# A change to a kernel

A Trainium2 kernel in raw Bass. Each change is traced through the code before it is run; then its result is given, and at the end why.

## The inputs

From the reference program:

~~~python
D_MODEL = 1024
BATCH = 1
SEQ = 512
DEPTH = 1
HEAD_DIM = 64
FOX_HEADS = 8
NSA_HEADS = 8
NSA_KV_HEADS = 2
CMP_BLOCK = 32
CMP_STRIDE = 16
CMP_HIDDEN = 256
SLC_BLOCK = 64
SLC_TOPK = 16
WINDOW = 512
Q_BLOCK = 128
N_GROUPS = 4
EXPERTS_PER_GROUP = 4
N_EXPERTS = N_GROUPS * EXPERTS_PER_GROUP
TOP_K_IN_GROUP = 2
D_EXPERT = 512
RMS_EPS = 1e-6
NEG_INF = -1e30
FORCE_SCORE = 1e4
FOX_W = FOX_HEADS * HEAD_DIM
NSA_W = NSA_HEADS * HEAD_DIM
NSA_KV_W = NSA_KV_HEADS * HEAD_DIM
IN_COLS = (FOX_W, FOX_W, FOX_W, FOX_HEADS,
           NSA_W, NSA_KV_W, NSA_KV_W, NSA_KV_W, NSA_KV_W, NSA_KV_W, NSA_KV_W, 3 * NSA_HEADS,
           D_MODEL, D_MODEL)
D_IN = sum(IN_COLS)
GRID_W = 64
EPS = 1e-6
NEG_INF_2 = -1e30
NA_HEADS = 8
NA_HEAD_DIM = 64
NA_WIN_H = 8
NA_WIN_W = 16
NA_QBLOCK_W = 16
NA_BAND_W = NA_QBLOCK_W + NA_WIN_W
NA_WIDTH = NA_HEADS * NA_HEAD_DIM
MLA_HEADS = 8
MLA_QK_NOPE = 64
MLA_QK_ROPE = 32
MLA_V_DIM = 64
MLA_Q_LORA = 256
MLA_KV_LORA = 128
MLA_QBLOCK = 128
def setup_inputs(seed=0):
    out = dict(first_inputs(seed))
    for name, value in second_inputs(seed + 1).items():
        if name != "x":
            out[name + "_2"] = value
    return out
def setup_inputs(seed=0):
    import zlib
    import numpy as np
    out = dict(_drawn_inputs(seed))
    spreads = {}
    factors = {'fox_q_g': 8.0,
     'fox_k_g': 4.316,
     'nsa_q_g': 8.0,
     'nsa_k_g': 7.517,
     'cmp_k_pos': 2.889,
     'b_group': 2.86,
     'b_router': 8.0,
     'mla_q_norm_g_2': 2.893,
     'ffn2_post_g_2': 3.368}
    for name, (base, spread) in spreads.items():
        noise = np.random.default_rng([zlib.crc32(name.encode()), seed]).standard_normal(out[name].shape)
        drawn = base * np.exp(spread * noise) if base else spread * noise
        out[name] = __import__('jax').numpy.asarray(drawn.astype(out[name].dtype))
    for name, factor in factors.items():
        out[name] = (out[name] * factor).astype(out[name].dtype)
    return out
~~~

## The kernel

This version passes the check below. Parts that the changes do not touch are left out, as marked.

~~~python
import numpy as np
P = 128
T, D = 512, 1024
NT = T // P
KD = D // P
H, DH = 8, 64
NE, NG, EPG, FE = 16, 4, 4, 512
NSLOT_BLOCKS = (2 * T + NE * (P - 1)) // P
F = 2816
NF = F // P
NCMP = 31
NEG = -1e30
STATIC = NE - 1
LAG = 2
CONSTS = {}
def _place(name, width):
    CONSTS[name] = (sum(w for _, w in CONSTS.values()), width)
for _name, _width in (("ident", P), ("flip", P), ("ones_upper", 896), ("dist", T), ("diag_mask", P),
                      ("cmp_dist", NT * NCMP), ("cmp_valid", 1), ("tri16", 256), ("iota_block", 8), ("slot_of", 16), ("over_of", 16),
# ... lines 20 to 25 stand in the diff
    tab = {}
    tab["ident"] = np.eye(P)
    tab["flip"] = np.eye(P)[::-1]
    tab["ones_upper"] = (p <= np.arange(896)[None] - 384)
    off = np.arange(T)[None] - 384 - p
# ... lines 31 to 46 left out
        tab[name] = fn(ang).astype(f).reshape(NT, P, 16).transpose(1, 0, 2).reshape(P, -1)
    masks = []
    for c0, band in ((0, 0), (16, 8), (48, 32)):
        col = c0 + np.arange(16)
        start = np.clip(col - 8, 0, 48)
        key = band + np.arange(32)
        ok = (key[None] >= start[:, None]) & (key[None] < start[:, None] + 16)
# ... lines 54 to 60 stand in the diff
    units, through = [], []
    own = [0]
    def unit(pieces, sem=None, value=None):
        if len(pieces) == 1:
            at, width, src = pieces[0]
# ... lines 66 to 115 left out
AT_COMPRESS, AT_MIX, AT_OUT, AT_FFN1 = 12, 16, 28, 32
# ... lines 117 to 120 left out
RAW = 2
JOBS = ([("ga", j) for j in range(8)] + [("fu", j) for j in range(8)] + [("gb", j) for j in range(8)]
# ... lines 123 to 125 left out
def fill_plan():
    items = [x for job in JOBS[:24] for x in job_items(job)]
    plan, at = [], 0
# ... lines 129 to 136 left out
def build_blocks(nc, w, out):
# ... lines 138 to 140 left out
    ALU, ACT, AX = mybir.AluOpType, mybir.ActivationFunctionType, mybir.AxisListType
    ds = bass.ds
    def sb(name, shape, dt=f32):
        return nc.alloc_sbuf_tensor(name, shape, dt)
    def view(ap, dims, off=0):
        return bass.AP(tensor=ap.tensor, offset=ap.offset + off, ap=[ap.ap[0]] + dims)
    const = sb("const", [P, NCONST])
# ... lines 148 to 150 left out
    isml = sb("isml", [P, 64], i32)
    sums = sb("sums", [P, 8])
    nmax = sb("nmax", [P, 8])
# ... lines 154 to 158 left out
    X_AT, H_AT, G_AT, RAW_AT, HT_AT, A_AT = 0, 4096, 8192, 10240, 22528, 30720
    LO_AT, HI_AT, AR = RAW_AT + 4096, RAW_AT + 8192, 17808
    areas = []
    for name, at, end in (("xarea", X_AT, H_AT), ("harea", H_AT, G_AT), ("garea", G_AT, RAW_AT), ("warea", RAW_AT, HT_AT),
                          ("tarea", HT_AT, A_AT), ("arena", A_AT, A_AT + AR)):
# ... lines 164 to 179 left out
    def whole(at, *shape):
        return area(at, shape, 0)
    def part(at, *shape):
        return area(at, shape, 1)
    def carve(at, *shape):
        return whole(A_AT + at, *shape)
    arena = areas[-1][2]
    xres, hn, gain = whole(X_AT, NT, D), whole(H_AT, NT, D), whole(G_AT, 2, D)
# ... lines 188 to 192 left out
    def c_(name):
        at, width = CONSTS[name]
        return const[:, at:at + width]
    ident, flip, upper, dist, diag_mask = (c_(n) for n in ("ident", "flip", "ones_upper", "dist", "diag_mask"))
    one_col = upper[:, 895:896]
    qT, kT, vf = carve(0, 4, T), carve(2048, 4, T), carve(4096, NT, 512)
    nqT, kkT = carve(6144, 4, T), carve(8192, 4, T)
# ... lines 200 to 206 stand in the diff
    blk_hi = [part(A_AT + 13440 + 1024 * k, 16, 62) for k in range(2)]
    blk_lo = [part(A_AT + 15488 + 1024 * k, 16, 62) for k in range(2)]
    hid = whole(X_AT + 2048, 2, 256)[0:62]
    hidc = whole(X_AT + 2560, 2, 2, 62)
    kcn = whole(X_AT + 2816, 2 * P)[0:NCMP]
    kcs, kcs_sq = whole(X_AT + 3072, P)[0:NCMP], whole(X_AT + 3200, P)[0:NCMP]
    PT = whole(H_AT, 2, 4, T)
    PB, tab, cumT = whole(X_AT, 4, T), whole(X_AT + 2048, 4, T), carve(13440 + 3 * T, T)
# ... lines 215 to 220 left out
    gates = small[:, 72:168]
    gcol = small[:, 168:172]
    posT = small[:, 172:204]
# ... lines 224 to 230 stand in the diff
    hid_hi, hid_lo = part(A_AT, HALF, T), part(A_AT + HALF * T, HALF, T)
    sgb = carve(2 * HALF * T, 2, T)
    qT2, kT2, Vband = carve(0, 4, T), carve(2048, 4, T), carve(4096, 4, 1024)
    v2, PB2 = carve(8192, NT, 512), carve(8192, 4, T)
# ... lines 235 to 242 left out
    cT_hi, cT_lo = part(HT_AT + 4 * T, 3, T), part(HT_AT + KD * T + 4 * T, 3, T)
    PBm, zero_tab = carve(10240, 4, T), carve(12288, T)
    qz, kf = carve(12800, NT, 768), whole(H_AT, NT, 768)
    ropes = whole(H_AT + 3072, 4, 256)
# ... lines 247 to 257 stand in the diff
        blk_ready blk_high blk_low cmp_psum gelu_done hidt_psum hidc_ready cmp2_psum kcn_ready kcn_psum kct_ready
# ... lines 259 to 266 stand in the diff
    s = {n: nc.alloc_semaphore(n) for n in names}
    units, through = weight_units(w)
    moe_in = [s[f"moe{i}"] for i in range(12)]
    raw_in = [s[f"raw{i}"] for i in range(RAW)]
    def moe_unit(b, i):
        if isinstance(b, int):
            count = 6 if b else 4
            if i >= count:
                b, i = b + 1, i - count
            n = 6 * b - 2 + i if b else i
            if b < STATIC:
                return n, n % 12, n // 12 + 1
        elif i >= 6:
            b, i = b + 1, i - 6
        return 6 * b - 2 + i, 6 + i, b - 7
    def moe_high(b, i):
# ... lines 283 to 285 left out
        if not (isinstance(n, int) and n < 2):
            act.wait_ge(s["moe_done"], n - 1)
        act.activation(w_hi[:, parity, :], moe_raw[slot], ACT.Copy).then_inc(s["moe_hi"], 1)
    def moe_low(b, i):
        dve, parity = nc.vector, i % 2
        n, slot, _ = moe_unit(b, i)
        dve.wait_ge(s["moe_hi"], n + 1)
        dve.tensor_tensor(w_lo[:, parity, :], moe_raw[slot], w_hi[:, parity, :].bitcast(f32), ALU.subtract)\
            .then_inc(s["moe_lo"], 1)
    def unit_through(eng, u, i=0):
        sem, value = through[u]
        eng.wait_ge(s[sem], i + value)
    def split_high(u, i=0):
        act = nc.scalar
        act.wait_ge(raw_in[u % RAW], 32 * (u // RAW + 1) + (i * 16))
        if u >= 2:
            unit_through(act, u - 2, i)
        act.activation(w_hi[:, u % 2, :], raw[:, u % RAW, :], ACT.Copy).then_inc(s["split_hi"], 1)
# ... lines 304 to 316 left out
    def make_phase(name):
# ... lines 318 to 322 left out
        for pair in range(len(heads) // 2):
            kind = heads[2 * pair][0]
# ... lines 325 to 328 left out
            for br in branches:
# ... lines 330 to 333 left out
                for i in range(NT):
                    for e_, h in enumerate(both):
# ... lines 336 to 338 left out
                        if kind in ("fox", "nsa") and br != "cmp":
# ... lines 340 to 342 left out
                            st.update(lhsT=q_of[:, P * i:P * i + P], rhs=k_of[:, 0:n], keys=n, mask=kind == "fox",
                                      blocks=[(P * j, P) for j in range(i + 1)])
# ... lines 345 to 347 left out
                        elif br == "cmp":
                            st.update(lhsT=half(nqT, h)[:, h // 2, P * i:P * i + P], rhs=half(kcT, h)[:, kv, :], keys=NCMP,
                                      blocks=[(0, NCMP)], rows=NCMP, table=c_("cmp_dist"), shift=NCMP * i,
# ... lines 351 to 357 left out
                        else:
                            st.update(lhsT=qTm[0:96, h, P * i:P * i + P], rhs=kTm[0:96, h, :], keys=T, table=zero_tab,
                                      blocks=[(P * j, P) for j in range(NT)])
# ... lines 361 to 381 left out
        return dict(name=name, units=units, steps=steps, groups=groups, pb={"first": PB, "na": PB2, "mla": PBm}[name],
                    tab={"first": [tab[:, k, :] for k in range(4)], "na": tab2, "mla": None}[name], n_pairs=len(heads) // 2)
# ... lines 384 to 386 left out
        ph.update(n0=n_steps, u0=n_units, p0=n_pairs)
# ... lines 388 to 402 left out
    def attend_pe(pe, ph, table=None, fill=None):
        steps, units, n0, u0 = ph["steps"], ph["units"], ph["n0"], ph["u0"]
# ... lines 405 to 451 left out
    def attend_dve(dve, ph, evac, table=None, fill=None):
        steps, n0 = ph["steps"], ph["n0"]
# ... lines 454 to 488 left out
    def attend_act(act, ph, evac, table=None, fill=None, split=None):
        steps, n0, u0 = ph["steps"], ph["n0"], ph["u0"]
# ... lines 491 to 494 left out
        for d in range(rounds + LAG):
# ... lines 496 to 500 left out
            for m in range(2 * (d - LAG), 2 * (d - LAG) + 2):
                if 0 <= m:
                    st = steps[m]
                    u = u0 + st["u"]
                    act.wait_ge(s["pt_psum"], n0 + m + 1)
# ... lines 506 to 511 left out
            for m in range(2 * d, 2 * d + 2):
                if m < len(steps):
                    st = steps[m]
                    act.wait_ge(s["scored"], n0 + m + 1)
                    if n0 + m >= 8:
                        act.wait_ge(s["recd"], n0 + m - 7)
                    k = (n0 + m) % 8
                    p = ph["pb"][:, (n0 + m) % 4, 0:st["keys"]]
                    nc.scalar.activation(p, p, ACT.Exp, bias=nmax[:, k:k + 1], scale=-1.0,
                                         accum_out=sums[:, k:k + 1]).then_inc(s["expd"], 1)
# ... lines 522 to 526 left out
    def attend_pool(pool, ph):
        steps, n0 = ph["steps"], ph["n0"]
        for m, st in enumerate(steps):
            pool.wait_ge(s["recd"], n0 + m + 1)
# ... lines 531 to 538 left out
    def fill_unit(job):
        kind, j = job
        per, at = {"ga": (2, AT_MIX), "fu": (4, AT_MIX + 4), "gb": (2, AT_MIX + 6), "nu": (4, AT_MIX + 10)}[kind]
        return at + j // per
    def fill_bank(job):
        kind, j = job
# ... lines 545 to 549 left out
    assert ENDS[("ga", 4)] > 4 * NT + LAG - 1
    def free_tab(eng, ph, g):
        if g >= 4:
            eng.wait_ge(s["scored"], ph["n0"] + ph["groups"][g - 4]["end"])
# ... lines 554 to 560 stand in the diff
        def _(sp):
            def piece(u, at, src):
                k, cols = src.shape[1], src.shape[2]
                return raw[:, u % RAW, at:at + k * cols].rearrange("p (c n) -> p c n", c=k)
            def feed(u):
                if u >= RAW:
                    sp.wait_ge(s["split_lo"], u - RAW + 1)
                for at, width, src in units[u]:
                    k, cols = src.shape[1], src.shape[2]
                    if width == 288 and cols == 8:
                        dst = raw[:, u % RAW, 0:k * width].rearrange("p (c n) -> p c n", c=k)[:, :, at:at + cols]
                    else:
                        dst = raw[:, u % RAW, at:at + k * width].rearrange("p (c n) -> p c n", c=k)[:, :, 0:cols]
# ... lines 574 to 590 stand in the diff
            for u in range(AT_OUT + 2, AT_FFN1):
                feed(u)
            def expert_unit(b, i, e):
                n, slot, _ = moe_unit(b, i)
                name, h = (("w_gate", i) if i < 2 else ("w_up", i - 2) if i < 4 else ("w_down", i - 4))
                if isinstance(n, int) and n >= 12 and b < STATIC:
                    sp.wait_ge(s["moe_lo"], n - 11)
                elif not isinstance(n, int):
                    sp.wait_ge(s["moe_lo"], n - 5)
# ... lines 600 to 606 left out
            for i in range(4):
                if i == 0:
                    sp.wait_ge(s["pv_psum"], len(first["units"]))
                if i == 3:
                    sp.wait_ge(s["mixed"], 16)
                expert_unit(0, i, 0)
            for b in range(1, STATIC):
                for i in range(6):
                    n = moe_unit(b, i)[0]
# ... lines 616 to 629 stand in the diff
                    expert_unit(b, i, e)
                before = expert(b - 1)
                for i in range(4, 6):
                    expert_unit(b, i, before)
            final = expert(last)
            for i in range(2):
                n, slot, _ = moe_unit(last + 1, i)
                sp.wait_ge(s["moe_lo"], 6 * last + i)
# ... lines 638 to 644 stand in the diff
                    sp.wait_ge(s["split_lo"], i + (u - RAW + 1))
                    for k in range(2):
# ... lines 647 to 652 stand in the diff
                        gate_up_unit(3 + q, 4 * i)
# ... lines 654 to 660 stand in the diff
            ffn_half(0, "ffn2", AT_FFN2)
            ffn_half(1, "ffn2", AT_FFN2)
            for t in range(NT):
                sp.wait_ge(s["res_ready"], 4 * 4 + t + 1)
                sp.dma_start(out[0, t * P:(t + 1) * P, :], xres[:, t, :]).then_inc(s["out_dma"], 16)
            sp.wait_ge(s["out_dma"], 16 * NT)
        @block.gpsimd
        def _(pool):
            steps_done = counter()
            def chained(ins):
                steps_done[0] += 1
                ins.then_inc(s["pool_step"], 1)
                pool.wait_ge(s["pool_step"], steps_done[0])
            gains = ["norm_mix_g", "norm_ffn_g", "ffn1_pre_g_2", "ffn1_post_g_2", "mix_pre_g_2", "mix_post_g_2",
                     "ffn2_pre_g_2", "ffn2_post_g_2"]
            def load_gain(k):
                if k >= 2:
                    pool.wait_ge(s["gain_used"], k - 1)
# ... lines 679 to 685 stand in the diff
            for k, name in enumerate(("cmp_k_pos", "cmp_v_pos")):
                pool.dma_start(pos_raw[16 * k:16 * k + 16, :], w[name][0].rearrange("(c two) d -> c (two d)", two=2))\
                    .then_inc(s["pos_in"], 16)
            pool.dma_start(forget, w["b_forget"].partition_broadcast(P)[:, 0, :]).then_inc(s["misc_in"], 16)
            pool.dma_start(small[:, 526:526 + 4], w["b_group"].partition_broadcast(P)[:, 0, :]).then_inc(s["misc_in"], 16)
            pool.dma_start(small[:, 530:530 + 16], w["b_router"].partition_broadcast(P)[:, 0, :]).then_inc(s["misc_in"], 16)
            for k, name in enumerate(("cmp_k_w2", "cmp_v_w2")):
                pool.dma_start(cmp_w2[:, k, :, :], w[name][0].rearrange("(c p) d -> p c d", p=P)).then_inc(s["misc_in"], 16)
            pool.dma_start(small[:, 600:856], w["mla_q_norm_g_2"].partition_broadcast(P)[:, 0, :]).then_inc(s["misc_in"], 16)
            pool.dma_start(small[:, 856:984], w["mla_kv_norm_g_2"].partition_broadcast(P)[:, 0, :]).then_inc(s["misc_in"], 16)
            for k, name in enumerate(("na_out_norm_g_2", "mla_out_norm_g_2")):
                pool.dma_start(small[:, 984 + 4 * k:988 + 4 * k], w[name].rearrange("a (c p) -> p (a c)", p=P))\
                    .then_inc(s["misc_in"], 16)
# ... lines 699 to 701 left out
            for g, last in enumerate((4, 8, 16, 24)):
                pool.wait_ge(s["z_evac"], last)
# ... lines 704 to 708 left out
                    chained(nc.gpsimd.tensor_tensor(sq[:, :, 0:P], zc[:, :, 256:384], zc[:, :, 256:384], ALU.mult))
                    nc.gpsimd.tensor_tensor(sq[:, :, P:2 * P], zd[:, :, 0:P], zd[:, :, 0:P], ALU.mult)\
                        .then_inc(s["sq_done"], 1)
# ... lines 712 to 746 stand in the diff
            nc.gpsimd.memset(rpbs[0:120, :], 0.0).then_inc(s["rpb_zero"], 1)
            pool.wait_ge(s["rpb_zero"], 1)
            pool.dma_start(rpbs[0:120, 16:47], w["na_rpb_2"][0].rearrange("h a b -> (h a) b")).then_inc(s["rpb_in"], 16)
# ... lines 750 to 769 left out
        def _(pe):
            def to_features(k, ready=None):
                for t in range(NT):
                    pe.wait_ge(s["hn_ready"], 4 * k + t + 1)
# ... lines 774 to 778 left out
            pe.wait_ge(s["const_in"], 16)
            to_features(0)
            pe.wait_ge(s["hT_low_ready"], 8)
            pe.wait_ge(s["pos_in"], 32)
# ... lines 783 to 867 left out
            def fill_chunk(job, c):
                kind, j = job
                n, u, bank = JOBS.index(job), fill_unit(job), ps[fill_bank(job)]
                chunks_, width = (8, 256) if kind in ("ga", "gb") else (4, 512)
# ... lines 872 to 917 left out
            pe.wait_ge(s["res_ready"], 4)
# ... lines 919 to 925 left out
            mm.then_inc(s["route_psum"], 1)
            pe.wait_ge(s["chosen"], 1)
            ones = upper[:, 768:896]
            for j in range(NT):
                mm = nc.tensor.matmul(ps[2][:, 0:16], ones, rt[:, 16 * j:16 * j + 16], start=j == 0, stop=j == NT - 1)
            mm.then_inc(s["route_psum"], 1)
            nc.tensor.matmul(ps[1][:, 0:64], upper[:, 384:512], rt[:, 0:64], start=True, stop=False)
            for j in range(NT - 1):
# ... lines 934 to 939 stand in the diff
                    for c in range(4):
                        mm = nc.tensor.transpose(ps[2 + h_][:, P * c:P * c + P], view(Xb, [[KD, P]], 4 * h_ + c), ident)
                    mm.then_inc(s["xtr_psum"], 1)
            def gate_up(b):
                pe.wait_ge(s["xt_low"], 2 * b + 2)
                for i in range(4):
                    n = moe_unit(b, i)[0]
                    pe.wait_ge(s["moe_lo"], n + 1)
# ... lines 948 to 951 left out
                    mm.then_inc(s["moe_done"], 1)
            def hidden_features(b):
                pe.wait_ge(s["hb_ready"], b + 1)
                for c in range(4):
                    mm = nc.tensor.transpose(ps[6][:, P * c:P * c + P], view(hb, [[4, P]], c), ident)
                mm.then_inc(s["htr_psum"], 1)
# ... lines 958 to 964 stand in the diff
                    pe.wait_ge(s["moe_lo"], n + 1)
                    for c in (2 * i, 2 * i + 1):
                        for hf in range(2):
                            at = 1024 * (c % 2) + 512 * hf
                            mm = products(ps[4 + hf], HT_hi[:, c, :], HT_lo[:, c, :], w_hi[:, i % 2, at:at + 512],
                                          w_lo[:, i % 2, at:at + 512], c == 0, c == 3)
                    mm.then_inc(s["moe_done"], 1)
# ... lines 972 to 978 left out
            for b in range(STATIC):
                expert_round(b)
            pe.wait_ge(s["routed"], 1)
            last = last_block(pe)
# ... lines 983 to 989 stand in the diff
                evac = 24 * (g // 2) + 8 * (g % 2)
                u0 = (AT_FFN1, AT_FFN1 + UNITS, AT_FFN2, AT_FFN2 + UNITS)[g]
                def gate_up_unit(v, i=0):
                    u = u0 + v
                    pe.wait_ge(s["split_lo"], i + (u + 1))
                    if v >= 2:
                        pe.wait_ge(s["ff_hid"], i + (base + v - 1))
                    elif g % 2:
                        pe.wait_ge(s["f_evac"], evac - 8 + 2 * v + 2)
                    for k in range(2):
                        for c in range(KD):
                            mm = products(ps[2 * (v % 2) + k], *weights(u, 1024 * k + P * c, P),
                                          hT_hi[:, c, :], hT_lo[:, c, :], c == 0, c == KD - 1)
                    mm.then_inc(s["unit_done"], 1)
                for v in range(3):
                    gate_up_unit(v)
                with pe.Fori(0, 2) as i:
                    for q in range(4):
                        gate_up_unit(3 + q, 4 * i)
                for j in range(0, HALF, 2):
                    u = u0 + HALF + j // 2
                    n = min(2, HALF - j)
                    pe.wait_ge(s["split_lo"], u + 1)
                    if j == 0 and g % 2:
                        pe.wait_ge(s["f_evac"], evac)
                    if j > 0:
                        pe.wait_ge(s["ff_hid"], base + HALF)
                    else:
                        pe.wait_ge(s["ff_hid"], base + HALF - 1)
                    for m in (4, 5, 6, 7, 0, 1, 2, 3) if j == 0 else range(8):
                        t, hf = divmod(m, 2)
                        if j == 0 and m == 0:
                            pe.wait_ge(s["ff_hid"], base + HALF)
                        for c in range(j, j + n):
                            col = 512 * (n * hf + c - j)
                            mm = products(ps[m], hid_hi[:, c, P * t:P * t + P], hid_lo[:, c, P * t:P * t + P],
                                          *weights(u, col, 512), c == 0, c == HALF - 1)
                        if j + n == HALF:
                            mm.then_inc(s["fd_psum"], 1)
                    if j + n < HALF:
                        mm.then_inc(s["unit_done"], 1)
# ... lines 1031 to 1136 left out
        def _(act):
            steps_done, roots = counter(), counter()
            def chained(ins):
                steps_done[0] += 1
                ins.then_inc(s["act_step"], 1)
                act.wait_ge(s["act_step"], steps_done[0])
# ... lines 1143 to 1204 left out
            def fox_table(g):
# ... lines 1206 to 1209 left out
                nc.scalar.activation(tab[:, g % 4, :], ps[7], ACT.Copy).then_inc(s["fox_tab"], 1)
# ... lines 1211 to 1228 left out
            def fill(m):
                for job, end in ENDS.items():
                    kind, j = job
                    if end == m - 1 and kind in ("ga", "gb"):
                        act.wait_ge(s["fill_psum"], JOBS.index(job) + 1)
# ... lines 1234 to 1239 left out
            for j in range(8):
                act.wait_ge(s["mix_sum"], j + 1)
                nc.scalar.activation(hT_hi[:, j, :], mixtmp[:, j % 2, :], ACT.Copy).then_inc(s["mix_high"], 1)
# ... lines 1243 to 1248 left out
            act.wait_ge(s["exp_in"], 1)
            nc.scalar.activation(rt[:, 1024:1044], rt[:, 1024:1044], ACT.Exp).then_inc(s["exp_out"], 1)
            def slot_high(b):
                for h_ in range(2):
                    act.wait_ge(s["xtr_psum"], 2 * b + (h_ + 1))
                    nc.scalar.activation(XT_hi[:, 4 * h_:4 * h_ + 4, :], ps[2 + h_].rearrange("p (c q) -> p c q", c=4),
                                         ACT.Copy).then_inc(s["xt_ready"], 1)
            def y_high(b, done):
# ... lines 1257 to 1263 stand in the diff
                moe_high(b, 2)
                moe_high(b, 3)
                act.wait_ge(s["moe_done"], n0 + 2)
                if not zero:
                    act.wait_ge(s["hb_ready"], b)
                nc.scalar.activation(sg, ps[0], ACT.Silu).then_inc(s["silu_done"], 1)
# ... lines 1270 to 1275 left out
                act.wait_ge(s["htr_psum"], b + 1)
                nc.scalar.activation(HT_hi, ps[6].rearrange("p (c q) -> p c q", c=4), ACT.Copy).then_inc(s["hts_ready"], 1)
# ... lines 1278 to 1285 left out
            act.wait_ge(s["routed"], 1)
            last = last_block(act)
# ... lines 1288 to 1294 left out
            def ffn_half(g):
                base = HALF * g
                u0 = (AT_FFN1, AT_FFN1 + UNITS, AT_FFN2, AT_FFN2 + UNITS)[g]
                def chunk(v, i=0):
                    unit_through(act, u0 + v, i)
                    if v >= 2:
                        act.wait_ge(s["ff_hid"], i + (base + v - 1))
                    nc.scalar.activation(sgb[:, v % 2, :], ps[2 * (v % 2)], ACT.Silu).then_inc(s["ff_silu"], 1)
                    split_high(u0 + v + 2, i)
                    act.wait_ge(s["gated"], i + (base + v + 1))
                    at = hid_hi[:, v, :] if isinstance(i, int) else hid_hi[:, ds(i + v, 1), :].rearrange("p a q -> p (a q)")
                    nc.scalar.activation(at, sgb[:, v % 2, :], ACT.Copy).then_inc(s["hid_high"], 1)
                for v in range(3):
                    chunk(v)
                with act.Fori(0, 2) as i:
                    for q in range(4):
                        chunk(3 + q, 4 * i)
                for v in range(HALF + 2, UNITS):
                    split_high(u0 + v)
                if g < 3:
                    split_high(u0 + UNITS)
                if g % 2 == 0:
                    for m in range(8):
                        t, hf = divmod(m, 2)
                        act.wait_ge(s["fd_psum"], 8 * g + m + 1)
                        nc.scalar.activation(hn[:, t, 512 * hf:512 * hf + 512], ps[m], ACT.Copy).then_inc(s["f_evac"], 1)
                    split_high(u0 + UNITS + 1)
# ... lines 1322 to 1377 left out
        def _(dve):
            steps_done, roots, gains_used, norms = counter(), counter(), counter(), counter()
            V = nc.vector
            def chained(ins):
                steps_done[0] += 1
                ins.then_inc(s["dve_step"], 1)
                dve.wait_ge(s["dve_step"], steps_done[0])
# ... lines 1385 to 1623 left out
            V.tensor_tensor(rt[:, 0:64], M[0], M[1], ALU.add).then_inc(s["chosen"], 1)
            gd = rt[:, 1024:1040].rearrange("p (t n) -> p t n", t=R)
            chained(V.tensor_tensor(gd, logits[:, :, 0:4], bc(top_g, 4), ALU.subtract))
            V.tensor_tensor(rt[:, 1040:1044], top2, top1, ALU.subtract).then_inc(s["exp_in"], 1)
            dve.wait_ge(s["exp_out"], 1)
            den, wts = rt[:, 1044:1048], rt[:, 1048:1056]
# ... lines 1630 to 1636 left out
            dve.wait_ge(s["route_psum"], 2)
            count, nov, off, over = rt[:, 448:464], rt[:, 464:480], rt[:, 480:496], rt[:, 496:512]
# ... lines 1639 to 1648 left out
            dve.wait_ge(s["route_psum"], 3)
            slot, beyond = rt[:, 800:864], rt[:, 944:1008]
            rank, by_tok = ps[1][:, 0:64].rearrange("p (t e) -> p t e", t=R), "p (t e) -> p t e"
            chained(V.scalar_tensor_tensor(out=beyond.rearrange(by_tok, t=R), in0=rank, scalar=float(P),
                                           in1=view(over, [[0, R], [1, 16]]), op0=ALU.is_gt, op1=ALU.mult))
            chained(V.tensor_tensor(slot.rearrange(by_tok, t=R), rank, view(c_("slot_of"), [[0, R], [1, 16]]), ALU.add))
            chained(V.tensor_tensor(slot, slot, beyond, ALU.add))
            pos = rt[:, 864:872]
# ... lines 1657 to 1663 stand in the diff
            eb = rt[:, 1600:1610]
            chained(V.tensor_reduce(eb[:, 2:10], cmp_, AX.X, ALU.add))
# ... lines 1666 to 1684 stand in the diff
                for i in (2, 3, 4):
                    moe_low(b, i)
                dve.wait_ge(s["silu_done"], b + 1)
                dve.wait_ge(s["moe_done"], n0 + 4)
                V.tensor_tensor(hb, ps[1], sg, ALU.mult).then_inc(s["hb_ready"], 1)
                if not zero:
                    moe_low(b, 5)
                slot_low(b + 1)
                if not zero:
                    moe_low(b, 6)
                moe_low(b, 5 if zero else 7)
# ... lines 1696 to 1719 stand in the diff
            norm_rows()
            free_gain(12)
            split_low(AT_FFN1 + 1)
            low_features(2)
            def ffn_half(g):
                base = HALF * g
                u0 = (AT_FFN1, AT_FFN1 + UNITS, AT_FFN2, AT_FFN2 + UNITS)[g]
                def chunk(v, i=0):
                    dve.wait_ge(s["ff_silu"], i + (base + v + 1))
                    V.tensor_tensor(sgb[:, v % 2, :], ps[2 * (v % 2) + 1], sgb[:, v % 2, :], ALU.mult).then_inc(s["gated"], 1)
                    split_low(u0 + v + 2, i)
                    dve.wait_ge(s["hid_high"], i + (base + v + 1))
                    lo, hi = (a[:, v, :] if isinstance(i, int) else a[:, ds(i + v, 1), :].rearrange("p a q -> p (a q)")
                              for a in (hid_lo, hid_hi))
                    V.tensor_tensor(lo, sgb[:, v % 2, :], hi.bitcast(f32), ALU.subtract).then_inc(s["ff_hid"], 1)
                for v in range(3):
                    chunk(v)
                with dve.Fori(0, 2) as i:
                    for q in range(4):
                        chunk(3 + q, 4 * i)
                for v in range(HALF + 2, UNITS):
                    split_low(u0 + v)
                if g % 2 == 0:
                    split_low(u0 + UNITS)
                    split_low(u0 + UNITS + 1)
                else:
                    for m in range(8):
                        t, hf = divmod(m, 2)
                        part = hn[:, t, 512 * hf:512 * hf + 512]
                        dve.wait_ge(s["fd_psum"], 8 * g + m + 1)
                        V.tensor_tensor(part, ps[m], part, ALU.add).then_inc(s["f_evac"], 1)
                    if g == 1:
                        split_low(u0 + UNITS)
# ... lines 1753 to 1774 left out
            V.memset(nmax[:, 0:1], 0.0).then_inc(s["cn_ready"], 1)
# ... lines 1776 to 1856 left out
def kernel(**inputs):
# ... lines 1858 to 1864 left out
    w["consts"] = nc.dram_tensor("in_consts", arrays["in_consts"].shape, _mybir.dt.float32, kind="ExternalInput").ap()
# ... lines 1866 to 1873 left out
~~~

## The check

Each version is built for the chip and then run in the instruction-level simulator with its race detector on. The run must end, and the outputs must be finite and agree with the reference within bounds. A version can fail by a data race, a semaphore race, a deadlock, NaN or inf, wrong values, a read of memory that it has not written, or a refusal by the build. The simulator fills memory that was never written with NaN and refuses most reads of bytes that still belong to an earlier tile.

## Change 1, to the kernel above

~~~diff
--- before.py
+++ after.py
@@ -20,6 +20,9 @@
                       ("iota4", 4), ("cos", NT * 16), ("sin", NT * 16), ("na_mask", 3 * 256)):
     _place(_name, _width)
 NCONST = sum(w for _, w in CONSTS.values())
+NB1 = NSLOT_BLOCKS + 1
+LISTS = dict(bound=(0, NB1), block=(NB1, NB1), row=(2 * NB1, P), assigned=(2 * NB1 + P, 8))
+NLIST = 2 * NB1 + P + 8
 def shape_constants():
     f = np.float32
     p = np.arange(P)[:, None]
@@ -54,7 +57,11 @@
         m = np.where(ok, 0.0, NEG)
         masks.append(np.broadcast_to(m[None, :, None, :], (8, 16, 8, 32)).reshape(P, 256))
     tab["na_mask"] = np.concatenate(masks, axis=1)
-    return np.concatenate([np.asarray(tab[n], f).reshape(P, w) for n, (_, w) in CONSTS.items()], axis=1)
+    j = np.arange(8)
+    lists = [np.broadcast_to(P * np.arange(NB1)[None], (P, NB1)), np.broadcast_to(1.0 + np.arange(NB1)[None], (P, NB1)),
+             np.broadcast_to(np.arange(P)[None] - float(P), (P, P)), 2 * (P * (j % 4)[None] + p) + j[None] // 4 + 1.0]
+    return np.concatenate([np.asarray(tab[n], f).reshape(P, w) for n, (_, w) in CONSTS.items()]
+                          + [np.asarray(a, f) for a in lists], axis=1)
 def weight_units(w):
     def chunks(m, c0, c1, lo, hi):
         return m[c0 * P:c1 * P, lo:hi].rearrange("(c p) n -> p c n", p=P)
@@ -200,7 +207,6 @@
     zc, zd = carve(10240, NT, 512), carve(12288, NT, 288)
     zs = [carve(13440, NT, 512), carve(15488, NT, 512), whole(X_AT, NT, 512)]
     pos_raw = carve(15488, P)[0:32]
-    zeros = carve(17536, 256)
     zk, sq = hn[:, 0:2, :].rearrange("p a b -> p (a b)").rearrange("p (t n) -> p t n", t=NT), \
         hn[:, 2:4, :].rearrange("p a b -> p (a b)").rearrange("p (t n) -> p t n", t=NT)
     blk = whole(X_AT, 2, 16 * 62)
@@ -224,7 +230,13 @@
     kcT = small[:, 208:270].rearrange("p (g n) -> p g n", g=2)
     vcmp = small[0:NCMP, 270:398]
     pos_turned = small[:, 400:432]
-    Xb, Yb, Yg, rt = carve(0, D), carve(6144, D), carve(7168, 4, D), carve(15360, 2048)
+    Xb, Yb, rt = carve(0, D), carve(6144, D), carve(15360, 2048)
+    Yt = [carve(7168, 2 * D), carve(9216, 2 * D), whole(HT_AT, 2 * D), whole(HT_AT + 2 * D, 2 * D)]
+    listc, in_row = carve(1024, NLIST), carve(4096, 8 * P)
+    def l_(name):
+        at, width = LISTS[name]
+        return listc[:, at:at + width]
+    y_list, x_list, y_now, x_now = isml[:, 0:NB1], isml[:, NB1:2 * NB1], isml[:, 61:62], isml[:, 62:63]
     XT_hi, XT_lo = part(A_AT + 2048, KD, P), part(A_AT + 3072, KD, P)
     sg, hb = carve(4096, 512), carve(4608, 512)
     HT_hi, HT_lo = part(A_AT + 5120, 4, P), part(A_AT + 5632, 4, P)
@@ -247,11 +259,11 @@
     sq_mla = carve(12800, 4, T)
     psum = nc.alloc_psum_tensor("psum", [P, 8, 512], f32)
     ps = [psum[:, i, :] for i in range(8)]
-    Xs = nc.dram_tensor("x_slots", (24 * P, D), f32, kind="Internal").ap()
-    Ys = nc.dram_tensor("y_slots", (NSLOT_BLOCKS * P, D), f32, kind="Internal").ap()
+    Xn = nc.dram_tensor("x_normed", (T, D), f32, kind="Internal").ap()
+    Ya = nc.dram_tensor("y_assigned", (2 * T, D), f32, kind="Internal").ap()
     Rp = nc.dram_tensor("rpb_padded", (H * 15, 64), f32, kind="Internal").ap()
     names = """x_in const_in moe0 moe1 moe2 moe3 moe4 moe5 moe6 moe7 moe8 moe9 moe10 moe11
-        moe_hi moe_lo moe_done y_stored gain_in0 gain_in1 gain_used head_gain_in pos_in misc_in
+        moe_hi moe_lo moe_done gain_in0 gain_in1 gain_used head_gain_in pos_in misc_in
         route_in hn_ready ht_psum ht_ready hT_low_ready var_ready root_ready dve_step act_step pool_step
         raw0 raw1 split_hi split_lo unit_done
         sumsq z_psum z_evac sq_done sq_used head_ready tr_psum tr_evac pos_psum pos_evac
@@ -259,8 +271,8 @@
         fox_u fox_l lf_ready gate_raw gates_ready cum_psum cum_ready
         tab_psum fox_tab na_tab mla_tab score_psum scored expd recd scaled pt_psum pt_ready pv_psum o_high o_evac o_sq
         fill_psum tan_done mix_sum mix_high mixed mix_psum res_ready
-        route_psum chosen exp_in exp_out slots_ready routed zero_ready zero_out scattered x_slot xtr_psum xt_ready xt_low
-        silu_done hb_ready htr_psum hts_ready hts_low yb_ready yb_high y_out y_back0 y_back1 y_back2 y_back3 y_used
+        route_psum chosen exp_in exp_out spread listed list_in routed xn_out columns x_slot xtr_psum xt_ready xt_low
+        silu_done hb_ready htr_psum hts_ready hts_low yb_high y_out y_back0 y_back1 y_back2 y_back3 y_used
         ff_silu gated hid_high ff_hid fd_psum f_evac
         z2_psum z2_evac rpb_in rpb_out rpb_zero xrev_in band_in cn_ready cn_psum ct_ready ct_low
         mla_psum mla_evac roped mt_psum mt_act mt_dve nrm_psum o2_psum o2_first out_dma""".split()
@@ -554,7 +566,7 @@
     def counter():
         return [0]
     def last_block(eng):
-        return eng.value_load(isml[0:1, 32:33], min_val=STATIC, max_val=NSLOT_BLOCKS - 1)
+        return eng.value_load(isml[0:1, 60:61], min_val=STATIC, max_val=NSLOT_BLOCKS - 1)
     block = nc.Block()
     with block, nc.allow_non_contiguous_dma(reason="gains of heads and outputs, a column each"):
         @block.sync
@@ -574,17 +586,11 @@
                     sp.dma_start(dst, src).then_inc(raw_in[u % RAW], 16)
             for t in range(NT):
                 sp.dma_start(xres[:, t, :], w["x"][0, t * P:(t + 1) * P, :]).then_inc(s["x_in"], 16)
-            sp.dma_start(const[:, :], w["consts"]).then_inc(s["const_in"], 16)
+            sp.dma_start(const[:, :], w["consts"][:, 0:NCONST]).then_inc(s["const_in"], 16)
             for u in range(AT_MIX):
                 feed(u)
-            sp.wait_ge(s["zero_ready"], 1)
             for u in range(AT_MIX, AT_OUT + 2):
                 feed(u)
-                k = u - AT_MIX
-                if k < 8:
-                    slots, a = (Xs, 24) if k < 4 else (Ys[2 * T:, :], NSLOT_BLOCKS - 2 * T // P)
-                    sp.dma_start(slots.rearrange("(a p) (k n) -> k p a n", p=P, k=4)[k % 4],
-                                 view(zeros, [[0, a], [1, 256]])).then_inc(s["zero_out"], 16)
             sp.wait_ge(s["pt_psum"], len(first["steps"]))
             for t in range(NT):
                 sp.dma_start(xres[:, t, :], w["x"][0, t * P:(t + 1) * P, :]).then_inc(s["x_in"], 16)
@@ -616,14 +622,17 @@
                     if n in (4, 5):
                         sp.wait_ge(s["split_lo"], AT_OUT + n - 1)
                     if n == 6:
+                        for t in range(NT):
+                            sp.wait_ge(s["hn_ready"], 4 + t + 1)
+                            sp.dma_start(Xn[t * P:(t + 1) * P, :], hn[:, t, :]).then_inc(s["xn_out"], 16)
                         sp.wait_ge(s["route_psum"], 1)
                     if n == 10:
-                        sp.wait_ge(s["scattered"], 16 * 8)
+                        sp.wait_ge(s["xn_out"], 16 * NT)
                     expert_unit(b, i, b if i < 4 else b - 1)
             sp.wait_ge(s["routed"], 1)
             last = last_block(sp)
             def expert(b):
-                return sp.value_load(isml[0:1, ds(b - STATIC + 9, 1)], min_val=0, max_val=NE - 1)
+                return sp.value_load(isml[0:1, ds(b - STATIC + 51, 1)], min_val=0, max_val=NE - 1)
             with sp.Fori(STATIC, last + 1) as b:
                 e = expert(b)
                 for i in range(4):
@@ -638,7 +647,7 @@
                 src = w["w_down"][0][ds(final, 1), :, :].rearrange("o (p c) f -> p (o c) f", p=P)
                 sp.dma_start(moe_raw[slot].rearrange("p (c f) -> p c f", c=2), src[:, 2 * i:2 * i + 2, :])\
                     .then_inc(moe_in[slot], 16)
-            def ffn_half(g, name, at):
+            def ffn_half(g, name, at, behind=None):
                 gu, first_chunk, u0 = w[name + "_w_gu_2"][0], HALF * g, at + UNITS * g
                 def gate_up_unit(v, i):
                     u = u0 + v
@@ -647,6 +656,8 @@
                         src = gu[:, ds(i * P + ((first_chunk + v) * P + k * F), P)].rearrange("(c p) n -> p c n", p=P)
                         sp.dma_start(piece(u, 1024 * k, src), src).then_inc(raw_in[u % RAW], 16)
                 for v in range(3):
+                    if v == RAW and behind:
+                        behind()
                     feed(u0 + v)
                 with sp.Fori(0, 2) as i:
                     for q in range(4):
@@ -654,7 +665,12 @@
                 for v in range(HALF, UNITS):
                     feed(u0 + v)
             sp.wait_ge(s["moe_lo"], 78)
-            ffn_half(0, "ffn1", AT_FFN1)
+            def load_assigned():
+                sp.wait_ge(s["y_out"], 16 * last + 16)
+                for t in range(NT):
+                    sp.dma_start(Yt[t], Ya[2 * P * t:2 * P * t + 2 * P, :].rearrange("(p k) d -> p (k d)", k=2))\
+                        .then_inc(s[f"y_back{t}"], 16)
+            ffn_half(0, "ffn1", AT_FFN1, load_assigned)
             ffn_half(1, "ffn1", AT_FFN1)
             for u in range(AT_MID, AT_FFN2):
                 feed(u)
@@ -679,7 +695,6 @@
                 pool.dma_start(gain[:, k % 2, :], w[gains[k]].partition_broadcast(P)[:, 0, :])\
                     .then_inc(s[f"gain_in{k % 2}"], 16)
             load_gain(0)
-            nc.gpsimd.memset(zeros, 0.0).then_inc(s["zero_ready"], 1)
             for k, name in enumerate(("fox_q_g", "fox_k_g", "nsa_q_g", "nsa_k_g")):
                 for a in (0, 64):
                     pool.dma_start(gcol[a:a + 64, k:k + 1], w[name].rearrange("a d -> d a")).then_inc(s["head_gain_in"], 16)
@@ -712,35 +727,49 @@
             attend_pool(pool, first)
             pool.wait_ge(s["mixed"], 16)
             load_gain(1)
-            pool.wait_ge(s["slots_ready"], 1)
-            pool.wait_ge(s["zero_out"], 128)
-            for k in range(2):
-                for t in range(NT):
-                    pool.indirect_dma_start(Xs[:, :], bass.IndirectOffsetOnAxis(ap=isml[:, 4 * k + t:4 * k + t + 1], axis=0),
-                                            hn[:, t, :], None).then_inc(s["scattered"], 16)
-            pool.wait_ge(s["scattered"], 16 * 8)
-            pool.dma_start(Xb, Xs[0:P, :]).then_inc(s["x_slot"], 16)
-            pool.wait_ge(s["xtr_psum"], 2)
-            pool.dma_start(Xb, Xs[P:2 * P, :]).then_inc(s["x_slot"], 16)
+            pool.dma_start(listc, w["consts"][:, NCONST:NCONST + NLIST]).then_inc(s["list_in"], 16)
+            x_bound, y_bound = pool.to_reg(T - 1), pool.to_reg(2 * T - 1)
+            def gather(index):
+                pool.indirect_dma_start(Xb, None, Xn[:, :], bass.IndirectOffsetOnAxis(ap=index, axis=0),
+                                        bounds_check=x_bound, oob_is_err=False).then_inc(s["x_slot"], 16)
+            def scatter(index):
+                pool.indirect_dma_start(Ya[:, :], bass.IndirectOffsetOnAxis(ap=index, axis=0), Yb, None,
+                                        bounds_check=y_bound, oob_is_err=False).then_inc(s["y_out"], 16)
+            def column(now, b):
+                nc.gpsimd.tensor_tensor(now, isml[:, ds(b, 1)], isml[:, 49:50], ALU.add).then_inc(s["columns"], 1)
+            def pause(k):
+                nc.gpsimd.tensor_tensor(sums[:, k:k + 1], sums[:, 2:3], sums[:, 2:3], ALU.mult).then_inc(s["columns"], 1)
+            pool.wait_ge(s["listed"], 2)
+            pool.wait_ge(s["xn_out"], 16 * NT)
+            gather(x_list[:, 0:1])
+            for b in range(STATIC):
+                pool.wait_ge(s["xtr_psum"], 2 * b + 2)
+                gather(x_list[:, b + 1:b + 2])
+                if b > 0:
+                    pool.wait_ge(s["yb_high"], b)
+                    scatter(y_list[:, b - 1:b])
             pool.wait_ge(s["routed"], 1)
             last = last_block(pool)
-            with pool.Fori(1, last + 1) as b:
+            nc.gpsimd.memset(isml[:, 49:50], 0).then_inc(s["columns"], 4 * STATIC)
+            pool.wait_ge(s["columns"], 4 * STATIC)
+            with pool.Fori(STATIC, last + 1) as b:
+                pool.wait_ge(s["y_out"], 16 * b - 16)
+                column(y_now, b - 1)
                 pool.wait_ge(s["xtr_psum"], 2 * b + 2)
-                pool.dma_start(Xb, Xs[ds(P * b + P, P), :]).then_inc(s["x_slot"], 16)
-                pool.wait_ge(s["yb_ready"], b)
+                column(x_now, b + (NB1 + 1))
+                pool.wait_ge(s["columns"], 4 * b + 2)
+                pause(0)
+                gather(x_now)
                 pool.wait_ge(s["yb_high"], b)
-                pool.dma_start(Ys[ds(P * b - P, P), :], Yb).then_inc(s["y_out"], 16)
-            pool.wait_ge(s["yb_ready"], last + 1)
+                pause(1)
+                scatter(y_now)
+            pool.wait_ge(s["y_out"], 16 * last)
+            column(y_now, last)
             pool.wait_ge(s["yb_high"], last + 1)
-            pool.dma_start(Ys[ds(P * last, P), :], Yb).then_inc(s["y_out"], 16)
-            pool.wait_ge(s["y_stored"], 1)
-            for t in range(NT):
-                for k in range(2):
-                    n = 2 * t + k
-                    if n >= 4:
-                        pool.wait_ge(s["res_ready" if k else "y_used"], (4 if k else 0) + t - 1)
-                    pool.indirect_dma_start(Yg[:, n % 4, :], None, Ys[:, :], bass.IndirectOffsetOnAxis(
-                        ap=isml[:, 4 * k + t:4 * k + t + 1], axis=0)).then_inc(s[f"y_back{n % 4}"], 16)
+            pause(3)
+            pool.wait_ge(s["columns"], 4 * last + 6)
+            pause(4)
+            scatter(y_now)
             for k in range(2, 5):
                 load_gain(k)
             pool.wait_ge(s["fd_psum"], 16)
@@ -934,6 +963,11 @@
                 mm = nc.tensor.matmul(ps[1][:, 16 * (j + 1):64], ones, view(rt, [[0, NT - 1 - j], [1, 16]], 16 * j),
                                       start=False, stop=j == NT - 2)
             mm.then_inc(s["route_psum"], 1)
+            pe.wait_ge(s["spread"], 2)
+            for j in range(2 * NT):
+                mm = nc.tensor.matmul(ps[7][:, 0:NB1], in_row[:, P * j:P * j + P], rt[:, 1280 + NB1 * j:1280 + NB1 * j + NB1],
+                                      start=j == 0, stop=j == 2 * NT - 1)
+            mm.then_inc(s["route_psum"], 1)
             def slot_features(b):
                 pe.wait_ge(s["x_slot"], 16 * b + 16)
                 for h_ in range(2):
@@ -958,7 +992,6 @@
             def down(b, first_unit):
                 pe.wait_ge(s["hts_low"], b + 1)
                 if not (isinstance(b, int) and b == 0):
-                    pe.wait_ge(s["yb_ready"], b)
                     pe.wait_ge(s["yb_high"], b)
                 for i in range(2):
                     n = moe_unit(b + 1, first_unit + i)[0]
@@ -983,7 +1016,6 @@
             with pe.Fori(STATIC, last + 1) as b:
                 expert_round(b)
             down(last, 0)
-            pe.wait_ge(s["yb_ready"], last + 1)
             pe.wait_ge(s["yb_high"], last + 1)
             def ffn_half(g):
                 base = HALF * g
@@ -1257,7 +1289,7 @@
                 act.wait_ge(s["moe_done"], done)
                 if not (isinstance(b, int) and b == 0):
                     act.wait_ge(s["y_out"], 16 * b)
-                nc.scalar.activation(Yb[:, 0:512], ps[4], ACT.Copy).then_inc(s["yb_high"], 1)
+                nc.scalar.activation(Yb, psum[:, 4:6, :].rearrange("p a b -> p (a b)"), ACT.Copy).then_inc(s["yb_high"], 1)
             def expert_round(b):
                 zero = isinstance(b, int) and b == 0
                 n0 = moe_unit(b, 0)[0]
@@ -1657,7 +1689,26 @@
             for k in range(2):
                 chained(V.tensor_tensor(rt[:, 880:944], slot, M[k], ALU.mult))
                 chained(V.tensor_reduce(pos[:, 4 * k:4 * k + 4], rt[:, 880:944].rearrange("p (t e) -> p t e", t=R), AX.X, ALU.add))
-            V.tensor_copy(isml[:, 0:8], pos).then_inc(s["slots_ready"], 1)
+            dve.wait_ge(s["list_in"], 16)
+            reached = rt[:, 1280:1280 + 8 * NB1].rearrange("p (j b) -> p j b", j=8)
+            blocks, low_row = rt[:, 1488:1496], rt[:, 1496:1504]
+            def per_block(name):
+                return view(l_(name), [[0, 8], [1, LISTS[name][1]]])
+            def of_assigned(ap, n):
+                return ap.unsqueeze(2).to_broadcast([P, 8, n])
+            chained(V.tensor_tensor(reached, of_assigned(pos, NB1), per_block("bound"), ALU.is_ge))
+            chained(V.tensor_reduce(blocks, reached, AX.X, ALU.add))
+            chained(V.scalar_tensor_tensor(out=low_row, in0=blocks, scalar=-float(P), in1=pos, op0=ALU.mult, op1=ALU.add))
+            V.tensor_tensor(in_row.rearrange("p (j n) -> p j n", j=8), of_assigned(low_row, P), per_block("row"), ALU.is_equal)\
+                .then_inc(s["spread"], 1)
+            chained(V.tensor_tensor(reached, of_assigned(blocks, NB1), per_block("block"), ALU.is_equal))
+            V.tensor_tensor(reached, reached, of_assigned(l_("assigned"), NB1), ALU.mult).then_inc(s["spread"], 1)
+            unused, entry = rt[:, 1504:1504 + NB1], ps[7][:, 0:NB1]
+            dve.wait_ge(s["route_psum"], 4)
+            chained(V.tensor_scalar(unused, entry, 0.0, float(1 << 21), ALU.is_equal, ALU.mult))
+            V.scalar_tensor_tensor(out=y_list, in0=entry, scalar=-1.0, in1=unused, op0=ALU.add, op1=ALU.add).then_inc(s["listed"], 1)
+            dve.wait_ge(s["listed"], 1)
+            V.tensor_scalar(x_list, y_list, 1, None, ALU.arith_shift_right).then_inc(s["listed"], 1)
             cmp_ = rt[:, 1152:1280].rearrange("p (b e) -> p b e", b=8)
             chained(V.tensor_tensor(cmp_, view(off, [[0, 8], [1, 16]]),
                                     c_("iota_block").unsqueeze(2).to_broadcast([P, 8, 16]), ALU.is_le))
@@ -1666,19 +1717,14 @@
             chained(V.tensor_scalar(eb[:, 2:10], eb[:, 2:10], float(NE - 1), None, ALU.min))
             for k in range(2):
                 chained(V.memset(eb[:, k:k + 1], float(STATIC - 1 + k)))
-            V.tensor_scalar(isml[:, 32:33], off[:, 15:16], float(STATIC), None, ALU.add)
-            V.tensor_copy(isml[:, 8:18], eb).then_inc(s["routed"], 1)
+            V.tensor_scalar(isml[:, 60:61], off[:, 15:16], float(STATIC), None, ALU.add)
+            V.tensor_copy(isml[:, 50:60], eb).then_inc(s["routed"], 1)
             def slot_low(b):
                 for h_ in range(2):
                     part = XT_lo[:, 4 * h_:4 * h_ + 4, :], XT_hi[:, 4 * h_:4 * h_ + 4, :]
                     dve.wait_ge(s["xt_ready"], 2 * b + (h_ + 1))
                     V.tensor_tensor(part[0], ps[2 + h_].rearrange("p (c q) -> p c q", c=4), part[1].bitcast(f32), ALU.subtract)\
                         .then_inc(s["xt_low"], 1)
-            def y_copy(b, done):
-                dve.wait_ge(s["moe_done"], done)
-                if not (isinstance(b, int) and b == 0):
-                    dve.wait_ge(s["y_out"], 16 * b)
-                V.tensor_copy(Yb[:, 512:1024], ps[5]).then_inc(s["yb_ready"], 1)
             def expert_round(b):
                 zero = isinstance(b, int) and b == 0
                 n0 = moe_unit(b, 0)[0]
@@ -1696,24 +1742,18 @@
                 dve.wait_ge(s["hts_ready"], b + 1)
                 V.tensor_tensor(HT_lo, ps[6].rearrange("p (c q) -> p c q", c=4), HT_hi.bitcast(f32), ALU.subtract)\
                     .then_inc(s["hts_low"], 1)
-                if not zero:
-                    y_copy(b - 1, n0 + 6)
             slot_low(0)
             for b in range(STATIC):
                 expert_round(b)
             last = last_block(dve)
             with dve.Fori(STATIC, last + 1) as b:
                 expert_round(b)
-            y_copy(last, moe_unit(last + 1, 1)[0] + 1)
-            dve.wait_ge(s["y_out"], 16 * last + 16)
-            V.memset(nmax[:, 0:1], 0.0).then_inc(s["y_stored"], 1)
             for t in range(NT):
+                dve.wait_ge(s[f"y_back{t}"], 16)
                 for k in range(2):
-                    n = 2 * t + k
-                    dve.wait_ge(s[f"y_back{n % 4}"], 16 * (n // 4 + 1))
                     if k:
                         dve.wait_ge(s["y_used"], t + 1)
-                    V.scalar_tensor_tensor(out=xres[:, t, :], in0=Yg[:, n % 4, :], scalar=wts[:, 4 * k + t:4 * k + t + 1],
+                    V.scalar_tensor_tensor(out=xres[:, t, :], in0=Yt[t][:, D * k:D * k + D], scalar=wts[:, 4 * k + t:4 * k + t + 1],
                                            in1=xres[:, t, :], op0=ALU.mult, op1=ALU.add)\
                         .then_inc(s["res_ready" if k else "y_used"], 1)
             split_low(AT_FFN1)
~~~

### Trace

1. Hunks in order.
- `LISTS`, `NLIST`, table: extra columns after `NCONST`; `NSLOT_BLOCKS` = (1024+2032)//128 = 23, `NB1` = 24, `NLIST` = 184.
- `zeros` removed, with its memset, the zero DMAs, `zero_ready`, `zero_out`.
- New `Yt[0..3]` (arena 7168, 9216; `HT_AT`, `HT_AT`+2048), `listc` (arena 1024..1208), `in_row` (arena 4096..5120), `y_list` = `isml` 0..24, `x_list` 24..48, `y_now` 61, `x_now` 62.
- `Xs`, `Ys` become `Xn`, `Ya`; semaphores `spread listed list_in xn_out columns` added.
- `last_block` reads column 60, `expert` reads b−15+51.
- SP: stores `hn` to `Xn` at n == 6; n == 10 waits `xn_out`; `load_assigned` runs before `feed(u0 + 2)`.
- Pool: load of `listc`, indirect `gather`/`scatter`, `column`, `pause`.
- PE: eight matmuls into `ps[7][:, 0:24]`; `yb_ready` waits dropped.
- ACT: `y_high` copies banks 4 and 5.
- DVE: list building, `y_copy` removed, final sum from `Yt`.

2. List arithmetic. `blocks` counts b with pos ≥ 128b, so it is floor(pos/128)+1; `low_row` = pos mod 128 − 128, matched by `row` = n − 128; `block` = 1+b. With `pos` column j = 4k+t, `assigned` = 2(128t+p)+k+1. The matmul gives entry[row, block] = assigned; `y_list` = entry−1 = 2·token+k, `x_list` = token. Empty slots give 2^21−1, shifted 2^20−1, both above the bounds 1023 and 511. `Yt[t]` viewed `(p k) d` holds k at columns D·k, as the final sum reads. The values are consistent.

3. `isml` columns. `eb` goes to 50..60; at b = 15 `expert` reads 51 = `eb[1]`, as old column 9 was. `final` at last = 22 reads 58. Column 49 is set by the Pool memset before `column` uses it. `column(x_now, b + 25)` at b = 22 reads 47, the last `x_list` column. No overlap among 0..48, 49, 50..60, 60, 61, 62.

4. `rt` ranges. `reached` 1280..1472, `blocks` 1488..1496, `low_row` 1496..1504, `unused` 1504..1528, `cmp_` ends at 1280, `eb` starts at 1600: disjoint. PE waits `spread` ≥ 2, both increments from DVE, before reading `in_row` and `reached`; `route_psum` then goes 3→4, which DVE awaits. `y_list` write reads `unused` after `chained`; the shift waits `listed` ≥ 1.

5. Does `in_row` collide with `sg`/`hb` (4096..5120)? ACT writes `sg` after `moe_done` ≥ n0+2, raised by gate matmuls that PE issues after the new ones; matmuls complete in program order, as the Trainium skill, "PSUM — Partial Sum Buffer", states. Earlier users of that area are buffers of the attention and of the mix, behind `res_ready`. `ps[7]` starts with `start=j == 0`; its last printed reader is `fox_table`, long before.

6. `listc` load. It follows `pool.wait_ge(s["mixed"], 16)`; the earlier users of arena 1024..1208, `qT` among them, are finished by then. `Xb` ends at 1024 and `XT_hi` starts at 2048. The `moe_raw` placement is left out.

7. `Xn`. Each store waits `hn_ready` ≥ 5+t; Pool waits `xn_out` ≥ 64, the full count of four DMAs. SP's n == 10 wait replaces `scattered` as the release of `hn`. Unit 6 is now delayed behind `hn_ready` 8, which the router matmul (`route_psum` 1, already awaited there) needs as well, so no new cycle.

8. Static Pool loop. Gather b+1 waits `xtr_psum` ≥ 2b+2, so `x_slot` has one DMA in flight. Scatter b−1 waits `yb_high` ≥ b; ACT's next write of `Yb` waits `y_out` ≥ 16b. At b = 14: gather 15, scatter 13, `y_out` reaches 224 = 16·15−16, the first dynamic wait. ACT now reads banks 4 and 5, and `down` waits `yb_high` ≥ b, covering both banks.

9. Does a skipped row leave `Xb` unwritten? Arena 0..1024 was written by an engine before, so stale but finite; such rows are computed row-wise and their scatter index is out of bounds. `Ya` receives all 1024 rows, one per assignment, with unique indices.

10. `columns` counts. Memset adds 60; Pool waits 60. Trip b = 15: `column(y_now)` 61, `column(x_now)` 62, wait ≥ 62, `pause(0)` 63, `pause(1)` 64. Trip 16 starts at 64 = 4b. All increments come from Pool's own queue, and at the wait for 4b+2 exactly 4b+2 have been issued, so the wait needs all of them. Tail: start 4·last+4, column +1, `pause(3)` +1, wait 4·last+6: exact.

11. Rewrites of the index columns. `column(y_now, b−1)` waits `y_out` ≥ 16b−16: scatters 0..b−2 complete, the last being the prior reader of `y_now`. `column(x_now)` follows `xtr_psum` ≥ 2b+2, which PE raises after `x_slot` ≥ 16b+16, the prior gather. Tail waits `y_out` ≥ 16·last. All three are closed.

12. `pause` on `sums`. It reads column 2 (written by ACT accumulations in attention, finite) and writes 0, 1, 3, 4. Is the write of column 0 in trip b+1 ordered after that of trip b? The wait `columns` ≥ 4(b+1)+2 includes both earlier pauses. Against ACT's earlier writes: Pool waited `recd` and `mixed`. Against ACT's later writes of `sums` in the second attention: `pause(0..3)` lie under the last `columns` wait, then the scatter and `y_out`. `pause(4)` raises `columns` to 4·last+7, which nothing awaits; the chain to ACT runs through the scatter issued after it and later Pool semaphores. A DMA's completion does not by itself prove the earlier Pool instruction finished, and the Trainium skill, "GPSIMD Engine Reference", warns that consecutive Pool instructions are no barrier between cores. Later Pool engine instructions with semaphores (`rpb_zero`, `attend_pool`) exist, but the lines linking them to ACT's write of column 4 are left out. This stays a possible race, not a shown one.

13. `load_assigned`. It waits `y_out` ≥ 16·last+16, all last+1 scatters, then loads four tiles, each on its own `y_back` semaphore. `Yt[0..1]` cover arena 7168..11264; `Yt[2..3]` cover `HT_AT`..+4096, the `hT` area. Readers of `hT` in routing precede `route_psum`; expert weight slots that may sit there are done: `y_out` follows `yb_high` last+1, after the final `moe_done`. The next `hT` write follows the norm, after DVE's sum. `hid_lo` (arena 5632..11264) is written by DVE later in program order, behind `res_ready` use in the norm.

14. Deadlock in `ffn_half`? Feeds u0, u0+1 are issued before the `y_out` wait; feed u0+2 waits `split_lo` u0+1, which DVE gives after the sum, and the loads are issued before that feed. The order is acyclic.

15. Legality. Indirect DMAs are on Pool; Pool touches no PSUM. DVE ops take one PSUM input each. The Pool integer add has all operands i32; the shift is i32 to i32. ACT reading two banks in one instruction is allowed on trn2 per the Trainium skill, "Advanced Engine Details and Errata". A register-offset operand on a Pool `tensor_tensor` and `bounds_check` as a register: the Trainium skill does not say. SBUF use does not grow.

16. Weighing. No certain fault is shown. Possible ones, in order: builder refusal of the new Pool forms, then the unawaited `pause(4)` write. The riskiest new access is the load into `Yt[2..3]` over the `hT` area, closed by `sp.wait_ge(s["y_out"], 16 * last + 16)`. The forecast is a pass, with moderate confidence.

Verdict before the run: it passes the check (chance of passing: 57 in 100).

### Result

The version passed the check.

## Why change 1 passed

A near version failed with a data race:

~~~text
RaceCondition: Single-core race (core 0)
WRITE(sums) without proper synchronization with prior op WRITE(sums) which is Pool instruction #196, but this WRITE is only synchronized with Pool instructions through #195.
Prior Instruction I-1286 :  PL TensorScalarPtr wait:S[columns]>=R[Pool_tmp_1275] out=[dt.float32@sums_set:[[8, 128], [1, 1]]] in=[dt.float32@sums_set+2:[[8, 128], [1, 1]], 1] op0=AluOpType.mult reverse0=False op1=AluOpType.bypass reverse1=False apply_transpose=False is_tensor_scalar_addr=False is_scalar_tensor_tensor=False is_tensor_tensor_scan=False negate_second_output=False 
[cut]
~~~

From that version to this one:

~~~diff
--- before.py
+++ after.py
@@ -736,4 +736,8 @@
                 pool.indirect_dma_start(Ya[:, :], bass.IndirectOffsetOnAxis(ap=index, axis=0), Yb, None,
                                         bounds_check=y_bound, oob_is_err=False).then_inc(s["y_out"], 16)
+            def column(now, b):
+                nc.gpsimd.tensor_tensor(now, isml[:, ds(b, 1)], isml[:, 49:50], ALU.add).then_inc(s["columns"], 1)
+            def pause(k):
+                nc.gpsimd.tensor_tensor(sums[:, k:k + 1], sums[:, 2:3], sums[:, 2:3], ALU.mult).then_inc(s["columns"], 1)
             pool.wait_ge(s["listed"], 2)
             pool.wait_ge(s["xn_out"], 16 * NT)
@@ -747,22 +751,23 @@
             pool.wait_ge(s["routed"], 1)
             last = last_block(pool)
-            nc.gpsimd.memset(sums[:, 0:1], 0.0).then_inc(s["columns"], 2 * STATIC)
+            nc.gpsimd.memset(isml[:, 49:50], 0).then_inc(s["columns"], 4 * STATIC)
+            pool.wait_ge(s["columns"], 4 * STATIC)
             with pool.Fori(STATIC, last + 1) as b:
                 pool.wait_ge(s["y_out"], 16 * b - 16)
-                nc.gpsimd.tensor_copy(y_now, isml[:, ds(b - 1, 1)]).then_inc(s["columns"], 1)
+                column(y_now, b - 1)
                 pool.wait_ge(s["xtr_psum"], 2 * b + 2)
-                nc.gpsimd.tensor_copy(x_now, isml[:, ds(b + (NB1 + 1), 1)]).then_inc(s["columns"], 1)
-                pool.wait_ge(s["columns"], 2 * b + 2)
-                nc.gpsimd.tensor_scalar(sums[:, 0:1], sums[:, 2:3], 1.0, None, ALU.mult)
+                column(x_now, b + (NB1 + 1))
+                pool.wait_ge(s["columns"], 4 * b + 2)
+                pause(0)
                 gather(x_now)
                 pool.wait_ge(s["yb_high"], b)
-                nc.gpsimd.tensor_scalar(sums[:, 0:1], sums[:, 2:3], 1.0, None, ALU.mult)
+                pause(1)
                 scatter(y_now)
             pool.wait_ge(s["y_out"], 16 * last)
-            nc.gpsimd.tensor_copy(y_now, isml[:, ds(last, 1)]).then_inc(s["columns"], 1)
+            column(y_now, last)
             pool.wait_ge(s["yb_high"], last + 1)
-            nc.gpsimd.tensor_scalar(sums[:, 0:1], sums[:, 2:3], 1.0, None, ALU.mult)
-            pool.wait_ge(s["columns"], 2 * last + 3)
-            nc.gpsimd.tensor_scalar(sums[:, 0:1], sums[:, 2:3], 1.0, None, ALU.mult)
+            pause(3)
+            pool.wait_ge(s["columns"], 4 * last + 6)
+            pause(4)
             scatter(y_now)
             for k in range(2, 5):
~~~

The fragile place is the filler writes to `sums` in Pool's dynamic loop. The deciding rule comes from the message: two Pool writes to the same bytes need a wait or an explicit drain between them, and queue order does not count.

In the near version every filler wrote `sums[:, 0:1]` with no increment. I-1286 is such a `tensor_scalar` carrying a `columns` wait, likely the one after `2 * b + 2`. The message orders the later write only after #195, likely the `x_now` copy. The racing write is likely the filler after the `yb_high` wait; the message is cut before naming it.

Here `pause(0)` and `pause(1)` write different columns and each increments `columns`. Trip b ends at 4b+4, so `pool.wait_ge(s["columns"], 4 * b + 2)` in trip b+1 needs 4b+6: both earlier pauses and both new `column` adds. At b = 15 the count runs 60, 62, 64, and trip 16 waits for 66. The tail uses columns 3 and 4, with `4 * last + 6` exact.

The warning cited in step 12 concerns reads across Q7 cores, not this write pair. The near version's fillers stored the same product into a scratch column, so harm on a chip is unlikely (not run).

The trace in hindsight. Steps 10 and 12 decided it: the `columns` count (60, 62, 64, tail 4·last+6) and the cross-trip order of the `sums` writes. Step 16 named the `Yt[2..3]` load as riskiest; the near version broke at the `sums` fillers instead.

The pass settles that the build accepts the register-offset Pool `tensor_tensor` and the register `bounds_check`, and that skipped rows do no harm in the simulator. The unawaited `pause(4)` stands in the passing version and raised no race; what orders it before ACT's later write is not printed, and the chip case is not run. Steps 5, 6, 9 and 13 rested on left-out lines: earlier arena users, `moe_raw` placement, the `hT` layout and `HALF`.

To carry over. When a change adds filler or scratch writes on Pool inside a loop, list every write to the same column, within a trip and across trips. Check by counting that a semaphore wait between each pair includes the increment of the earlier write or of a later Pool compute instruction, or that an explicit drain stands between them.
